# A change to a kernel

A Trainium2 kernel in raw Bass. Each change is traced through the code before it is run; then its result is given, and at the end why.

## The inputs

From the reference program:

~~~python
D_MODEL = 1024
BATCH = 1
SEQ = 1024
DEPTH = 1
D_MIX = 2 * D_MODEL
D_CONV = D_MIX // 2
D_LRU = D_MIX - D_CONV
CONV_GROUPS = 8
LRU_HEADS = 8
LRU_HEAD_DIM = D_LRU // LRU_HEADS
CONV_KERNEL = 31
SHORT_CONV = 4
LRU_C = 8.0
D_IN = 3 * D_CONV + 2 * D_LRU
EPS = 1e-6
GRID_W = 64
CTX_LEN = 256
N_MIXERS = 2
M_HEADS = 4
M_DV = D_MODEL // M_HEADS
M_DK = M_DV // 2
M_CHUNK = 128
M_PROJ = 2 * M_HEADS * M_DK + 2 * M_HEADS * M_DV + 4 * M_HEADS
F_GROUPS = 8
F_GROUP_DIM = D_MODEL // F_GROUPS
FFN_DIM = 2816
CONV_W = 3
_drawn_inputs = setup_inputs
def setup_inputs(seed=0):
    out = dict(first_inputs(seed))
    for name, value in second_inputs(seed + 1).items():
        if name != "x":
            out[name + "_2"] = value
    return out
def setup_inputs(seed=0):
    import zlib
    import numpy as np
    out = dict(_drawn_inputs(seed))
    spreads = {}
    factors = {'dw_b': 3.961,
     'cln_b': 6.651,
     'pw2_b': 3.675,
     'br': 8.0,
     'bi': 5.924,
     'ffn_conv_b_2': 7.823}
    for name, (base, spread) in spreads.items():
        noise = np.random.default_rng([zlib.crc32(name.encode()), seed]).standard_normal(out[name].shape)
        drawn = base * np.exp(spread * noise) if base else spread * noise
        out[name] = __import__('jax').numpy.asarray(drawn.astype(out[name].dtype))
    for name, factor in factors.items():
        out[name] = (out[name] * factor).astype(out[name].dtype)
    return out
~~~

## The kernel

This version passes the check below. Parts that the changes do not touch are left out, as marked.

~~~python
from contextlib import ExitStack
import concourse.bass as bass
from concourse import mybir
F32 = mybir.dt.float32
F32R = mybir.dt.float32r
ALU = mybir.AluOpType
ACT = mybir.ActivationFunctionType
ds = bass.ds
P = 128
EPS = 1e-6
BIG = 1e30
GRID = 64
def block_pair_kernel(nc, A, out):
    x, ctx = A["x"][0], A["ctx_2"][0]
    SEQ, D = x.shape
    CTX = ctx.shape[0]
    KD = D // P
    NT = SEQ // P
    NC = CTX // P
# ... lines 20 to 23 left out
    HEADS, DK, DV = 4, P, D // 4
    ALL = CTX + SEQ
    NCH = ALL // P
    HQ = HEADS * DK
# ... lines 28 to 32 left out
    VW = DV + 1
    O_PAIRS = (HQ // P + KD) // 2
    mod_w, w_in, pw2_w, w_out = A["mod_w"][0], A["w_in"][0], A["pw2_w"][0], A["w_out"][0]
    ada_w, m_in_w, m_out_w = A["ada_w_2"][0], A["m_in_w_2"][0], A["m_out_w_2"][0]
# ... lines 37 to 39 left out
    xT_d = dram("xT_d", [D, SEQ])
    ctxT_d = dram("ctxT_d", [D, CTX])
    cs_d = dram("cs_d", [D, SEQ])
    x2_d = dram("x2_d", [D, SEQ])
# ... lines 44 to 47 left out
    um_d = dram("um_d", [2, NCH, 2 * HEADS, P])
    v_d = dram("v_d", [NCH, P, D])
    act_d = dram("act_d", [FFN, SEQ])
    x3_d = dram("x3_d", [D, SEQ])
# ... lines 52 to 77 left out
    with ExitStack() as ctxs:
# ... lines 79 to 84 left out
        def share(total, *events):
            at_count = 0
            for name, n in events:
                shared[name] = (total, at_count)
                at_count += n
        share("x_high", ("xh_L1", KD), ("xh_G1", KD), ("xh_G2", KD), ("xh_G3", KD), ("xh_c", KD), ("xh_Gx", KD), ("xh_r", NT), ("xh_G6", 2 * KD), ("xh_G7", KF))
        share("x_low", ("xl_L1", KD), ("xl_G1", KD), ("xl_G2", KD), ("xl_G3", KD), ("xl_c", KD), ("xl_Gx", KD), ("xl_r", NT), ("xl_G6", 2 * KD), ("xl_G7", KF))
        share("dve_stage", *((n, 1) for n in ("stage_zero", "pv", "diag", "mod_ok", "pj", "sc_ok", "ln_diag", "n1_ms", "n1_diag", "n1_diag1", "n1_copy", "lf_sb", "rows_sb", "rec_zero", "h_rec0", "h_rec1", "n2_diag0", "n3_diag0", "n2_diag1", "n3_diag1", "n4_diag0", "n4_diag1")))
        share("pe_stage", *((n, 1) for n in ("c_ps", "stage_ps", "r_ps", "ctxT_ps", "mean_ps", "var_ps", "ln_r", "stat1_ps", "n1_r2", "n1_r1", *(f"{n}{h}" for h in range(2) for n in ("n2_ps", "n3_ps")), "n4_ps0", "n4_ps1")))
        share("act_stage", *((n, 1) for n in ("rms", "lam_e", "ctxn", "ln_sd", "n1_sd1", "n1_sd2", "f_e", "n2_sd0", "n3_sd0", "n2_sd1", "n3_sd1", "n4_sd0", "n4_sd1")))
        for a, b, n in (("xsh", "w_ok", KD), ("xsl", "va_ok", KD), ("i_ok", "kw_ok", KD), ("r_ok", "t_ps", KD), ("th_ok", "e_ok", KD),
                        ("m2", "q2_ok", KD), ("mult_ok", "d_ok", KD), ("lx_sb", "s_ps", KD), ("ls_sb", "den_ps", KD), ("a_ok", "num_ps", KD),
                        ("xT_sb", "hs_ok", NT)):
            share(f"{a}_then_{b}", (a, n), (b, 0))
        share("act_rows", ("side_tmp", (SIDE - 1) * (KD - 1)), ("ln_sq", KD), ("sq_ok", KD), ("ysq_ok", 2 * KD), ("zsq_ok", 3 * KD))
# ... lines 100 to 106 stand in the diff
        for n, name in enumerate(("g_in", "g_high", "g_low")):
            share(f"x_in{n}_then_v_out{n}", (f"x_in{n}", 16), (name, KD * (32 if n == 0 else 1)), (f"v_out{n}", 0))
        share("x_in3_then_v_bias_in", ("x_in3", 16), ("g_used", KD), ("v_bias_in", 0))
        for a, b, n in (("xT_ps", "v_ps", NT), ("h_t", "v_sb", KD)):
            share(f"{a}_then_{b}", (a, n), (b, 0))
        share("c_in_then_lf_out", ("c_in", 16), ("lf_out", 0))
        share("pool_stage", ("msum_zero", 1), ("pads_zero", 1))
        for v in range(2):
            share(f"pair_in{v}", (f"oq_in{v}", 16 * O_PAIRS), (f"q_in{v}", 0))
        for name, n in (("hi", 7), ("lo", 7), ("used", 7)):
            share(f"pair_{name}", (f"oq_{name}", n * O_PAIRS), (f"q_{name}", 0))
        share("pair_weight_sums", ("os_ok", 4 * O_PAIRS), ("s_ok", 0))
        share("pair_bank_sums", ("osum_ok", 7 * O_PAIRS), ("sum_ok", 0))
        share("pair_first_copy", ("opair_copy", O_PAIRS), ("pair_copy", 0))
        share("pair_token_high", ("tk_hi", 3 * KD // 2), ("t3_hi", KD // 2), ("xt_hi", 0))
        share("pair_token_low", ("tk_lo", 3 * KD // 2), ("xt_lo", 0))
        share("pair_token_sums", ("tk_sum", 3 * KD // 2), ("t3_sum", KD // 2), ("t3_lo", KD // 2), ("t23_add", 0))
        def ev(name):
            name = shared.get(name, (name, 0))[0]
            if name not in sems:
                sems[name] = sem(name)
            return sems[name]
# ... lines 129 to 132 left out
        def at(name, n):
            return ev(name), n + (1 if name in BEGIN_AT_ONE else shared.get(name, (name, 0))[1])
        with nc.sbuf_tensor("mod_tiles", [P, 2 * KD, SEQ], F32) as mod_t:
# ... lines 136 to 138 left out
        with nc.sbuf_tensor("ctx_memory", [P, 4 * SEQ], F32) as ctx_mem:
# ... lines 140 to 146 left out
        with nc.sbuf_tensor("combined_tokens", [P, 4, KD // 2, SEQ // 2], F32R) as CT:
# ... lines 148 to 178 left out
        T = [SCR[:, 0:SEQ], SCR[:, VP:VP + SEQ]] + [SCR[:, VP + LP + SEQ * n:VP + LP + SEQ * (n + 1)] for n in range(5)]
# ... lines 180 to 182 left out
        ls_t, sg_t, vc_t, th_t, cs_t = (b2[:, n * D:(n + 1) * D] for n in range(3, 8))
        ada_t = [b2[:, n * D:(n + 1) * D] for n in (3, 6, 7)]
        EARLY, LATE = 2, 4
        ada_acc = [(T[0], T[3]), (T[1], T[6])]
        side_t = [b2[:, n * D:(n + 1) * D] for n in range(3)] + [T[5]] + [b2[:, n * D:(n + 1) * D] for n in range(3)]
        gate_acc = ctx_mem[:, SEQ:2 * SEQ]
        def early_sums(n):
# ... lines 190 to 196 stand in the diff
        xsH = XCH[:].rearrange("p k t -> p (k t)")[:, 0:SEQ]
        xsL = XCL[:].rearrange("p k t -> p (k t)")[:, 0:SEQ]
# ... lines 199 to 205 left out
        LATE_PS = PS[2][:, SEQ // 2:SEQ // 2 + LATE * KD]
        cn = B1[:, 4:6, :].rearrange("p a (b t) -> p (a b) t", t=CTX)
        xs_t, r_t, i_t, a_t, msum_t = T[2:7]
        kctx = b1[:, 2 * ALL:2 * ALL + HQ // P * CTX].rearrange("p (h t) -> p h t", t=CTX)
        ctx_t = SCR[:, VP + LP + 3 * SEQ:].rearrange("p (c d) -> p c d", c=NC)
        HALF = SEQ // 2
# ... lines 212 to 218 left out
        H = [strips(mod_t[:, 0:KD, :], n) for n in range(4)] + [halves(ctx_mem[:, SEQ * n:SEQ * (n + 1)]) for n in range(4)]
# ... lines 220 to 273 left out
        def o_column(s):
            return HQ + 2 * P * s if s < K_PAIRS else 2 * HQ + D + 2 * P * (s - K_PAIRS)
# ... lines 276 to 288 left out
        M = []
        for d, flat in enumerate((b1, b2)):
# ... lines 291 to 296 left out
            loaded = [("q", HQ, HEADS), ("k", HQ, HEADS), ("U", HQ, HEADS), ("M", HQ, HEADS), ("va", HEADS * VW, HEADS)]
            n_loaded = sum(n for _, n, _ in loaded)
            m["slots"] = []
            second_slot = (2 * ALL, HQ)[d]
            for slot, (buf, off) in enumerate(((SCR, d * n_loaded), (flat, second_slot))):
                take(buf, off, *loaded)
                m["slots"].append({name: m[name] for name, _, _ in loaded} | {
# ... lines 304 to 316 left out
        def chunk_of(n, d):
            if isinstance(n, int):
                return n if d == 0 else (NC - 1 - n if n < NC else NC + NCH - 1 - n)
            return n if d == 0 else n * -1 + (NC + NCH - 1)
# ... lines 321 to 350 left out
        CX = Product(HQ // P, tiles=HQ // P + 1)
        Q_TILES, QK_TILES = HQ // P, 2 * HQ // P
# ... lines 353 to 360 left out
        K_PAIRS = (QK_TILES - Q_TILES) // 2
        DIRECT = [len(range(n, Q_TILES + 1, 2)) for n in range(2)]
        PAIR = GxG.T % 2
        STORES = [n + O_PAIRS for n in DIRECT]
        v_bias = T[6]
        v_stage = [b1[:, 2 * ALL + LATE * D + HALF * n:2 * ALL + LATE * D + HALF * (n + 1)] for n in range(3)]
# ... lines 367 to 375 left out
        KT_BANK = G5.T % 2
        assert KT_BANK == H_PS[0]
        KT, QK = PS[KT_BANK][:, 0:HQ], PS[1 - KT_BANK][:, 0:HQ]
        DC = [PS[b][:, HALF:HALF + VW] for b in (KT_BANK, 1 - KT_BANK)]
# ... lines 380 to 412 left out
        def bc(a, n):
            return a.rearrange("p (h o) -> p h o", o=1).to_broadcast([a.shape[0], a.shape[1], n])
        def recurrence(eng, prepare, heads, readout=None):
# ... lines 416 to 420 left out
            assert NC == 2 and NT % 2 == 0
# ... lines 422 to 428 left out
        def is_final(x):
# ... lines 430 to 435 stand in the diff
        block = ctxs.enter_context(nc.Block())
        @block.sync
        def _(sp):
# ... lines 439 to 447 left out
            def l1_load(U):
                if U < 2 * KD:
                    unit(U, U % 2, cols_of(w_in, 0, KD, (1 - U % 2) * D + P * (U // 2)))
# ... lines 451 to 453 left out
                unit(U, U % 2, cols_of(w_in, 0, KD, part * D + P * i))
# ... lines 455 to 459 left out
            def ada_load(n):
# ... lines 461 to 463 left out
                w, c = (mod_w, 2 * D) if h == 0 else (ada_w, D * (h - 1))
                sp.dma_start(ada_t[n % 3], w[P * k:P * (k + 1), c:c + D]).then_inc(ev(f"ada_in{n % 3}"), 16)
            for t in range(2 * KD):
                k, c = t % KD, (D, 0)[t // KD]
                sp.dma_start(mod_t[:, t, :], mod_w[P * k:P * (k + 1), c:c + D]).then_inc(ev(f"mod_in{t // 2}"), 16)
            l1_load(0)
            l1_load(1)
            for q in range(KD):
                sp.wait_ge(*at(f"mod_in{q}", 32))
# ... lines 473 to 483 left out
            for U in range(4, 2 * KD):
                l1_load(U)
                for n in range(3 + 4 * (U - 4), min(3 + 4 * (U - 3), (1 + EARLY) * KD)):
# ... lines 487 to 504 left out
            def cs_load(t, s, i):
                sp.wait_ge(*at(f"cs_free{s}", i))
                sp.dma_start(T[s], cs_d[ds(P * t, P), :]).then_inc(ev(f"cs_in{s}"), 16)
            sp.wait_ge(*at("cs_out", 16 * KD))
            sp.wait_ge(*at("xl_G1", KD))
            sp.wait_ge(*at("conv_ok", KD))
# ... lines 511 to 527 stand in the diff
            sp.wait_ge(*at("xl_G3", KD))
            sp.dma_start(cn, ctxT_d.rearrange("(k p) t -> p k t", p=P)).then_inc(ev("ctx_in"), 16)
# ... lines 530 to 538 left out
            def proj_unit(t):
                slot = (GxG.U + t) % 2
                if t >= V_FIRST:
                    (_, half), u = V_PASSES[(t - V_FIRST) // 4], (t - V_FIRST) % 4
                    rows, c = V_STEP * P * u, 2 * HQ + HALF * half
# ... lines 544 to 547 left out
            def proj_store(e):
                s = e % 2
                sp.wait_ge(*at("proj_sb", e + 1))
                dst, src = (gates_d, stage[s][P - 4 * HEADS:P, :]) if e == 0 else \
                    (qkvo_d[NC:NCH, :, e - 1, :].rearrange("c p t -> p c t"), stage[s][:, CTX:ALL].rearrange("p (c t) -> p c t", t=P))
                sp.dma_start(dst, src).then_inc(ev(f"proj_out{s}"), 16)
# ... lines 554 to 559 left out
            for t in range(CX.n):
                unit(CX.U + t, (CX.U + t) % 2, cols_of(m_in_w, 0, KD, HQ + P * t))
# ... lines 562 to 564 left out
            for c in range(NC):
# ... lines 566 to 580 left out
            sp.wait_ge(*at("kctx_out", 16 * NC))
            sp.dma_start(RI[0:HEADS, :], gates_d[0:HEADS, :]).then_inc(ev("rows_in"), 16)
            sp.dma_start(UN[0][32:32 + HEADS, :], gates_d[2 * HEADS:3 * HEADS, :]).then_inc(ev("rows_in"), 16)
            sp.dma_start(v_bias, A["m_in_b_2"][0][2 * HQ:2 * HQ + D].rearrange("(o n) -> o n", o=1).to_broadcast([P, D])).then_inc(ev("v_bias_in"), 16)
# ... lines 585 to 596 left out
            def rows_store():
                sp.wait_ge(*at("rows_sb", 1))
                for q, (f, b) in enumerate(zip(RQ, UN)):
                    for d, r in enumerate((f[0:HEADS, :], b[32:32 + HEADS, :])):
                        row = (2 * q + d) * HEADS
                        dst, src = (rows_d[row:row + HEADS, :], r) if q < 3 else \
                            (um_d[d][:, (q - 3) * HEADS:(q - 2) * HEADS, :].rearrange("c h t -> h c t"), r.rearrange("h (c t) -> h c t", t=P))
# ... lines 604 to 610 stand in the diff
                sp.dma_start(m["va"][:, :, 0:DV], v_d[c].rearrange("p (h e) -> p h e", h=HEADS)).then_inc(ev(f"chunk_in{d}{slot}"), 16)
                n_rows = 2 * HEADS if outputs else HEADS
                sp.dma_start(m["UM" if outputs else "U"], um_d[d, c, 0:n_rows].rearrange("(o h) t -> o h t", o=1).to_broadcast([P, n_rows, P])).then_inc(ev(f"chunk_in{d}{slot}"), 16)
# ... lines 614 to 633 left out
            def gate_load(n):
                sp.dma_start(by_block(H_GATE[n]), qkvo_d[NC + ORDER[n], :, GATE_ROW // P - KD:GATE_ROW // P, :].rearrange("p (a b) t -> p a b t", a=2)).then_inc(ev(f"o_in{n % 4}"), 16)
            pair_load(0)
            v_store(3)
            for s in range(O_PAIRS):
# ... lines 639 to 641 left out
                        sp.wait_ge(*at(f"v_out{n}", 16 * len(range(n, NCH * 2, 3))))
                    sp.dma_start(ROWS, rows_d[0:NCOL, :]).then_inc(ev("gate_rows_in"), 16)
# ... lines 644 to 662 stand in the diff
                half_unit(t)
            sp.wait_ge(*at("hs_ok", NT))
# ... lines 665 to 700 left out
            def act_load(n):
                if n >= KD + 4:
                    sp.wait_ge(*at("xl_G7", n - 3))
                sp.dma_start(act_in_t[n % 4], act_d[n * P:(n + 1) * P, :]).then_inc(ev(f"act_in{n % 4}"), 16)
# ... lines 705 to 736 left out
        def _(pool):
# ... lines 738 to 744 left out
            nc.gpsimd.memset(avg[:], 1.0 / D).then_inc(step.sem, 1)
# ... lines 746 to 783 left out
            for j in range(KD):
# ... lines 785 to 794 left out
                if j == KD - 3:
                    pool.wait_ge(*at("ada_used", EARLY))
# ... lines 797 to 828 left out
            for u in range(2, KD + 1):
                low(G1.U + u, (G1.U + u) % 2)
# ... lines 831 to 837 stand in the diff
            low_tiles(CX)
            low_tiles(GxG)
# ... lines 840 to 854 left out
            for q in range(7 * O_PAIRS):
# ... lines 856 to 859 left out
                elif i in (5, 6) and 0 < s < O_PAIRS - 1:
                    for n in range(2 * i - 10, 2 * i - 8):
# ... lines 862 to 874 stand in the diff
                t, q = H[n].rearrange("p a (b e) -> p a b e", b=2), slice(HEADS * n, HEADS * (n + 1))
                tt(t, t, small[:, 5, q].rearrange("p (a b e) -> p a b e", a=2, e=1).to_broadcast([P, 2, 2, DV]), ALU.mult).then_inc(ev("hn_ok"), 1)
# ... lines 877 to 935 left out
            for q in range(LAST_Q):
# ... lines 937 to 940 left out
                elif 6 <= q <= 9:
                    weight_sum(1, q - 6)
                elif i in (5, 6) and 0 < s < PAIRS - 1:
# ... lines 944 to 965 left out
        def _(act):
# ... lines 967 to 1006 left out
            f(small[:, 1, 0:NT + NC], small[:, 0, 0:NT + NC], ACT.Sqrt, scale=1.0 / D, bias=eps[:]).then_inc(ev("rms"), 1)
# ... lines 1008 to 1057 left out
            def side_init(j):
# ... lines 1059 to 1062 left out
                f(side_t[j][:, 0:d], bias.to_broadcast([P, d]), ACT.Copy).then_inc(ev("side_init"), 1)
# ... lines 1064 to 1151 left out
            act.wait_ge(*at("ada_summed", early_sums((1 + EARLY) * KD)))
# ... lines 1153 to 1177 left out
            for k in range(KD):
# ... lines 1179 to 1181 left out
                if k >= 2:
                    act.wait_ge(*at("xl_G2", k - 1))
# ... lines 1184 to 1226 left out
            def proj(e, bias, ctx=False):
# ... lines 1228 to 1230 left out
                act.wait_ge(*at(f"proj_out{s}", 8 * e - 8 * s))
                if ctx:
                    step.sig(f(stage[s][:, 0:CTX], PS[2 + s][:, 0:CTX], ACT.Identity, bias=bias))
                step.sig(f(stage[s][:, CTX:ALL], PS[b][:], ACT.Identity, bias=bias))
                step.wait()
# ... lines 1236 to 1243 stand in the diff
            for t in range(1, Q_TILES + 1):
                if t >= 2:
# ... lines 1246 to 1278 left out
            def o_finish(s, v):
                act.wait_ge(*at("osum_ok", SUMS * s + (4, 7)[v]))
                row = stage[v][:, CTX:ALL]
                if s < K_PAIRS:
                    c = Q_TILES + 2 * s + v
                    step.link(f(row, row, ACT.Identity, bias=pcol("m_in_b", c)))
                else:
                    t = 2 * (s - K_PAIRS) + v
# ... lines 1287 to 1289 left out
                act.dma_start(qkvo_d[NC:NCH, :, c, :].rearrange("c p t -> p c t"), row.rearrange("p (c t) -> p c t", t=P)).then_inc(ev(f"proj_out{v}"), 16)
# ... lines 1291 to 1313 left out
            act.wait_ge(*at("oq_used", 7 * O_PAIRS))
            high_at(G5.U, 0)
# ... lines 1316 to 1324 stand in the diff
                    ins = f(m["M"][:, h, :], m["M"][:, h, :], ACT.Exp, scale=-1.0, bias=gate_col(COLS, 0, n, d)[:, h:h + 1])
                ins.then_inc(ev("e_ok"), 1)
# ... lines 1327 to 1488 left out
            def down_high(g, first, end):
                for k in range(first, end):
# ... lines 1491 to 1493 left out
                    else:
                        act.wait_ge(*at(f"act_in{n % 4}", 16 * (n // 4 - KD // 4 + 1)))
# ... lines 1496 to 1588 left out
        def _(pe):
            mm = nc.tensor.matmul
            def product(ps, w, kc, X, n, ready=None, before=0, release=None, narrow=None):
                XHt, XLt = X
                step_n = min(n, 512)
# ... lines 1594 to 1684 left out
            def scale_tile(k):
                pe.wait_ge(*at(f"mod_in{k // 2}", 32))
# ... lines 1687 to 1697 left out
            for c in range(NC):
# ... lines 1699 to 1709 left out
            def gate_column(step_n):
                if step_n % 2 == 0 and step_n // 2 < KD:
                    c = step_n // 2
                    mm(PS[2][:, 2 * EARLY * KD + c:2 * EARLY * KD + c + 1], gate_acc[:, c * P:(c + 1) * P], ones[:], start=True, stop=True)
            def ada_column(h, step_n):
                if step_n < 2 * KD:
                    n, acc = 2 * KD * h + step_n, ada_acc[h][step_n % 2]
                    c = step_n // 2
                    ins = mm(PS[2][:, n:n + 1], acc[:, c * P:(c + 1) * P], ones[:], start=True, stop=True)
                    if step_n == 2 * KD - 1:
# ... lines 1720 to 1737 left out
            for U in range(2, 2 * KD):
                if U == 9:
                    pe.wait_ge(*at("ada_summed", early_sums((1 + EARLY) * KD)))
# ... lines 1741 to 1767 left out
            for t in range(2, KD):
# ... lines 1769 to 1772 left out
                elif t == KD - 2:
                    pe.wait_ge(*at("ln_sum", KD - 1))
                    token_sums(PS[3], T[5], event="var_ps")
                elif t == KD - 1:
                    pe.wait_ge(*at("ln_diag", 1))
                    stat(PS[3], T[6], event="ln_r")
                b = (G1.T + t) % 2
# ... lines 1780 to 1788 stand in the diff
            group(G2, release="x_used_G2", opened=True, narrow=late_columns)
            group(G3, "xl_G3")
# ... lines 1791 to 1818 left out
            def v_block(n, c, U, u):
                if u == 0:
                    if n >= 8:
                        pe.wait_ge(*at("v_sb", n - 7))
                    elif n >= 4:
# ... lines 1824 to 1826 left out
            def v_pass(p, blocks):
                for u in range(4):
# ... lines 1829 to 1831 left out
                    for kk in range(V_STEP):
                        k = V_STEP * u + kk
                        for i, c in enumerate(blocks):
                            if k == 0:
                                v_block(V_BLOCKS * p + i, c, U, u)
                            X_H, X_L, t0 = (XCH, XCL, P * c) if c < NC else (XH, XL, P * (c - NC))
# ... lines 1838 to 1844 left out
            def o_product(s, i):
# ... lines 1846 to 1862 left out
                elif s == 0 and i == 6:
# ... lines 1864 to 1868 left out
            for s in range(O_PAIRS):
# ... lines 1870 to 1873 left out
                        last = nc.tensor.transpose(COLS_BANK[:, NCOL * c:NCOL * (c + 1)], ROWS[:, P * c:P * (c + 1)], ident[0:NCOL, 0:NCOL])
                    last.then_inc(ev("cols_ps"), 1)
# ... lines 1876 to 1884 stand in the diff
                if not is_final(x):
                    if x:
# ... lines 1887 to 1890 left out
                if seq:
# ... lines 1892 to 1894 left out
                        pe.wait_ge(*at("osum_ok", SUMS * O_PAIRS))
                    for h in range(HEADS):
# ... lines 1897 to 1904 stand in the diff
                        pe.wait_ge(*at("num_free", HEADS * (y - 1) + h + 1))
                    mm(num_bank(h), w["p"][:, h, :], m["va"][:, h, :], start=True, stop=False)
                    mm(num_bank(h), w["q2"][:, h, :], w["C"][:, h, :], start=False, stop=True).then_inc(ev("num_ps"), 1)
                def update(h):
# ... lines 1909 to 1913 left out
                    mm(DC[h % 2], w["kw"][:, h, :], m["va"][:, h, :], start=True, stop=True).then_inc(ev("dc_ps"), 1)
# ... lines 1915 to 1932 left out
            def read_transposes(n):
# ... lines 1934 to 1938 left out
                elif n == 1:
                    pe.wait_ge(*at("p_ok", 2 * NT))
                elif n == 2:
                    pe.wait_ge(*at("yT_ok", 1))
                elif n in (3, 4):
# ... lines 1944 to 2003 left out
            for t in range(2, 2 * KD):
# ... lines 2005 to 2009 left out
                elif t == KD + 1:
# ... lines 2011 to 2141 left out
        def _(dve):
# ... lines 2143 to 2166 left out
            def mod_sum(q, n):
                o, k = (T[4], T[0])[q], BY_DVE[q][n]
                t = KD * q + k
                dve.wait_ge(*at(f"mod_in{t // 2}", 32))
# ... lines 2171 to 2280 left out
            def add_product(acc, w, k, v, out=None):
                if k == 0:
                    return V.tensor_scalar(acc, w, CA[:, 0, 2 + v:3 + v], None, ALU.mult)
                return V.scalar_tensor_tensor(out=acc if out is None else out, in0=w, scalar=CA[:, k, 2 + v:3 + v], in1=acc, op0=ALU.mult, op1=ALU.add)
            def gate_sum():
                for n in range(KD):
                    dve.wait_ge(*at(f"ada_in{n % 3}", 16 * (n // 3 + 1)))
# ... lines 2288 to 2293 left out
            def ada_sum(h):
                for k in range(KD):
                    n = KD * (h + 1) + k
                    dve.wait_ge(*at(f"ada_in{n % 3}", 16 * (n // 3 + 1)))
                    for v in range(2):
                        dve.wait_ge(*at("ada_summed", max(early_sums(n) + v - 1, KD)))
                        add_product(PS[2 + v][:], ada_t[n % 3], k, v, ada_acc[h][v] if k == KD - 1 else None).then_inc(ev("ada_summed"), 1)
# ... lines 2301 to 2311 left out
            for h in range(EARLY):
                ada_sum(h)
            dve.wait_ge(*at("ada_summed", early_sums((1 + EARLY) * KD)))
            conv_steps(0, CONV_AT[0])
            dve.wait_ge(*at("ada_used", EARLY))
            step.link(V.tensor_tensor(MOD[:, 2 * KD:3 * KD], PS[2][:, 2 * EARLY * KD:(2 * EARLY + 1) * KD], pvec("mod_b", 3 * KD)[:, 2 * KD:3 * KD], ALU.add))
            step.link(V.tensor_scalar(SC[:, 1, :], MOD[:, 2 * KD:3 * KD], 1.0, None, ALU.add))
            V.tensor_copy(ADA[:, 0:EARLY * KD, :], PS[2][:, 0:2 * EARLY * KD].rearrange("p (c t) -> p c t", t=2)).then_inc(ev("ada_sb"), 1)
# ... lines 2320 to 2344 left out
            ready = EARLY * KD
# ... lines 2346 to 2348 left out
            stt = V.scalar_tensor_tensor
            step.link(stt(out=SC[:, 4, :], in0=ADA[:, KD:2 * KD, 1], scalar=1.0, in1=pvec("pre_mix_g_2", KD), op0=ALU.add, op1=ALU.mult))
            step.link(stt(out=SC[:, 5, :], in0=ADA[:, KD:2 * KD, 0], scalar=1.0, in1=pvec("pre_mix_g_2", KD), op0=ALU.add, op1=ALU.mult))
# ... lines 2352 to 2370 left out
            def ln_low(k):
                dve.wait_ge(*at("xh_G2", k + 1))
                V.tensor_tensor(XL[:, k, :], T[2 + k % 2], XH[:, k, :].bitcast(F32), ALU.subtract).then_inc(ev("xl_G2"), 1)
# ... lines 2374 to 2396 left out
            def g2(t, s, i, ps, tk):
                dve.wait_ge(*at(f"cs_in{s}", 16 * i + 16))
                stt(out=B1[:, ds(t, 1), :].rearrange("p a t -> p (a t)"), in0=ps[:], scalar=pcol("pw2_b", t), in1=T[s],
# ... lines 2400 to 2403 left out
            dve.wait_ge(*at("xl_G2", KD))
            def g2_tile(t):
                b = (G2.T + t) % 2
                dve.wait_ge(unit_used, G2.U + t + 3)
                g2(t, t % 2, t // 2, PS[b], taken[b])
# ... lines 2409 to 2416 stand in the diff
                late_sums(sum(LATE_AFTER[:t]), sum(LATE_AFTER[:t + 1]))
            def g3_low(first, end):
# ... lines 2419 to 2428 left out
            step.link(stt(out=SC[:, 7, :], in0=ADA[:, 4 * KD:5 * KD, 0], scalar=1.0, in1=pvec("pre_ffn_g_2", KD), op0=ALU.add, op1=ALU.mult))
            step.link(V.tensor_tensor(SC[:, 8, :], ADA[:, 5 * KD:6 * KD, 0], pvec("post_ffn_g_2", KD), ALU.mult))
            def g3(t, s, i, ps, tk):
# ... lines 2432 to 2435 left out
                stt(out=row, in0=T[2], scalar=SC[:, 1, :][:, ds(t, 1)], in1=T[s], op0=ALU.mult, op1=ALU.add).then_inc(ev("x1_ok"), 1)
                dve.wait_ge(*at("x1_ok", t + 1))
                dve.sem_inc(ev(f"res_free{s}"), 1)
            def x1_sums(t, s, i, ps, tk):
# ... lines 2440 to 2443 left out
                stt(out=T[6], in0=T[3], scalar=SC[:, 2, :][:, ds(t, 1)], in1=T[6], op0=ALU.mult, op1=ALU.add).then_inc(ev("ssq_ok"), 1)
# ... lines 2445 to 2463 left out
            step.link(V.tensor_scalar(small[:, 3, 0:2 * NT], small[:, 4, 0:2 * NT], float(D), None, ALU.mult))
            for dst, q, event in ((T[6], 1, "n1_diag"), (T[3], 0, "n1_diag1")):
                V.tensor_tensor(dst.rearrange("p (c t) -> p c t", t=P), ident[:].rearrange("p (o t) -> p o t", o=1).to_broadcast([P, NT, P]),
                                bc(small[:, 3, NT * q:NT * (q + 1)], P), ALU.mult).then_inc(ev(event), 1)
            dve.wait_ge(*at("n1_r2", 1))
            def x_low(k):
                dve.wait_ge(*at("xh_Gx", k + 1))
                stt(out=XL[:, k, :], in0=T[4 + k % 2], scalar=ADA[:, k, 0:1], in1=XH[:, k, :].bitcast(F32), op0=ALU.add, op1=ALU.subtract).then_inc(ev("xl_Gx"), 1)
            for k in range(KD):
                if k >= 2:
                    dve.wait_ge(*at("xl_Gx", k - 1))
                stt(out=T[4 + k % 2], in0=B2[:, k, :], scalar=SC[:, 5, k:k + 1], in1=PS[3][:], op0=ALU.mult, op1=ALU.mult).then_inc(ev("x2n"), 1)
# ... lines 2476 to 2483 left out
            for k in range(KD):
                stt(out=B2[:, k, :], in0=B2[:, k, :], scalar=pcol("final_g", k), in1=T[0], op0=ALU.mult, op1=ALU.mult).then_inc(ev("x2_sb"), 1)
# ... lines 2486 to 2529 left out
            stt(out=LS[:, 0, :], in0=LS[:, 0, :], scalar=0.0, in1=LS[:, 4, :], op0=ALU.min, op1=ALU.subtract).then_inc(ev("lf_sb"), 1)
# ... lines 2531 to 2551 left out
            step.link(V.tensor_tensor(by_chunk(RO), by_chunk(RI), by_chunk(RM)[:, :, P - 1:P].to_broadcast([36, NCH, P]), ALU.subtract))
            step.link(V.tensor_tensor(by_chunk(RZ), bc(mprev[:], P), by_chunk(RM), ALU.subtract))
            def bank_sum_pair(s, n):
                i = (1, 4, 3, 5, 6, 3, 2)[n]
                dve.wait_ge(*at("oq_used", 7 * s + max(i, (1, 4, 4, 5, 6, 6, 6)[n]) + 1))
                if n == 0:
                    dve.wait_ge(*at("opair_copy", s + 1))
                    dve.wait_ge(*at("proj_out0", 16 * (DIRECT[0] + s)))
                else:
                    dve.wait_ge(*at("osum_ok", SUMS * s + (0, 1, 2, 3, 3, 5, 5)[n]))
                if n == 5:
                    dve.wait_ge(*at("proj_out1", 16 * (DIRECT[1] + s)))
# ... lines 2564 to 2602 left out
            def zero_state():
                for d in range(2):
                    step.link(V.memset(M[d]["C"], 0.0))
                    for m in M[d]["slots"]:
                        step.link(V.memset(m["va"][:, :, DV:VW], 1.0))
                dve.sem_inc(ev("rec_zero"), 1)
            for s in range(O_PAIRS):
                for n in range(SUMS if s < O_PAIRS - 1 else 5):
# ... lines 2611 to 2613 left out
                    elif s == O_PAIRS - 1 and n == 1:
                        zero_state()
# ... lines 2616 to 2623 stand in the diff
                if x == 0:
                    for h in range(5, SUMS):
                        bank_sum_pair(O_PAIRS - 1, h)
                if seq:
                    dve.wait_ge(*at("s_ps", y + 1))
                    dve.wait_ge(*at("e_ok", y + 1))
                    V.tensor_tensor(w["p"], QK.rearrange("p (h n) -> p h n", h=HEADS), m["M"], ALU.mult).then_inc(ev("p_ok"), 1)
            def heads(k, slot, d, seq):
                n, x, j, y = indices(k, slot, d)
                final, add = is_final(x), seq and j >= NT // 2
                last = P - 1 if d == 0 else 0
# ... lines 2635 to 2641 stand in the diff
                    for h in range(2):
                        update(h)
                if seq:
# ... lines 2645 to 2648 left out
                    step.link(stt(out=r, in0=DEN, scalar=-1.0, in1=gate_col(ECOL, 0, n, d), op0=ALU.mult, op1=ALU.max))
# ... lines 2650 to 2654 left out
                if add:
# ... lines 2656 to 2658 left out
                    for h in range(HEADS):
                        stt(out=head(q, h), in0=num_bank(h)[:, 0:DV], scalar=rec_t[d][:, h:h + 1], in1=head(q, h),
                            op0=ALU.mult, op1=ALU.add).then_inc(ev("num_free"), 1)
                if not final:
                    dve.wait_ge(*at("c_ok", HEADS * x + HEADS))
                    dve.sem_inc(ev(f"chunk_free{d}"), 1)
# ... lines 2665 to 2671 left out
            def read_norm(n):
# ... lines 2673 to 2678 left out
                V.tensor_tensor(t, t, small[:, 5, q].rearrange("p (a b e) -> p a b e", a=2, e=1).to_broadcast([P, 2, 2, DV]), ALU.mult).then_inc(ev("hn_ok"), 1)
# ... lines 2680 to 2704 left out
            def half_norms(h):
# ... lines 2706 to 2708 left out
                for k in range(KD):
                    y, x3 = part(B1[:, k, :], h), part(B2[:, k, :], h)
                    step.link(V.tensor_tensor(y, y, PS[2][:, HALF:SEQ], ALU.mult))
                    stt(out=x3, in0=y, scalar=SC[:, 6, k:k + 1], in1=x3, op0=ALU.mult, op1=ALU.add).then_inc(ev(f"x3_sb{h}"), 1)
                half_reciprocal("n3", PS[3], part(T[4], 1), h)
                dve.wait_ge(*at(f"x3_sb{h}", KD))
                def h2_low(k):
                    dve.wait_ge(*at("xh_G6", KD * h + k + 1))
                    stt(out=part(XL[:, k, :], h), in0=part(B1[:, k, :], h), scalar=ADA[:, 3 * KD + k, 0:1], in1=part(XH[:, k, :], h).bitcast(F32),
                        op0=ALU.add, op1=ALU.subtract).then_inc(ev("xl_G6"), 1)
                for k in range(KD):
                    stt(out=part(B1[:, k, :], h), in0=part(B2[:, k, :], h), scalar=SC[:, 7, k:k + 1], in1=PS[3][:, HALF:SEQ], op0=ALU.mult, op1=ALU.mult).then_inc(ev(f"h2_t{h}"), 1)
# ... lines 2721 to 2731 left out
            def tok_low(i, k):
# ... lines 2733 to 2737 left out
                elif i == 4:
                    ins = stt(out=L_t[:, k, :], in0=tok(k + HK, 1), scalar=ADA[:, 3 * KD + HK + k, 0:1], in1=high, op0=ALU.add, op1=ALU.subtract)
                else:
                    ins = stt(out=L_t[:, k, :], in0=tok(k, 1), scalar=BD[:, k:k + 1], in1=high, op0=ALU.add, op1=ALU.subtract)
                ins.then_inc(ev("xt_lo"), 1)
            def conv_sides(c, n):
# ... lines 2744 to 2746 left out
                def sides(g, t):
                    step.link(stt(out=rows(t)[:, :, 1:GRID], in0=rows(g)[:, :, 0:GRID - 1], scalar=pcol("ffn_conv_w", c),
# ... lines 2749 to 2880 left out
~~~

## The check

Each version is built for the chip and then run in the instruction-level simulator with its race detector on. The run must end, and the outputs must be finite and agree with the reference within bounds. A version can fail by a data race, a semaphore race, a deadlock, NaN or inf, wrong values, a read of memory that it has not written, or a refusal by the build. The simulator fills memory that was never written with NaN and refuses most reads of bytes that still belong to an earlier tile.

## Change 1, to the kernel above

~~~diff
--- before.py
+++ after.py
@@ -100,7 +100,7 @@
         share("dve_rows", ("side_read", KD - 1), ("ln_sub", KD), ("ln_sum", KD - 1), ("ln_t", KD), ("yconv_ok", KD), ("x1_ok", KD),
               ("x2n", KD), ("x2_sb", KD), *((f"{n}{h}", KD) for h in range(2) for n in ("x3_sb", "h2_t")))
         for n in range(4):
-            share(f"tile_in{n}", (f"mod_in{n}", 32), (f"ada_in{n}", 16 * KD if n < 3 else 0), (f"late_in{n}", 16 * len(range(n, 4 * KD, 3)) if n < 3 else 0), (f"act_in{n}", 0))
+            share(f"tile_in{n}", (f"mod_in{n}", 32), (f"ada_in{n}", 16 * KD if n < 3 else 0), (f"late_in{n}", 16 * len(range(n, 4 * KD, 5))), (f"act_in{n}", 0))
         for s in range(2):
             share(f"cs_tile_in{s}", (f"mod_in{4 + s}", 32), (f"cs_in{s}", 0))
             share(f"res_tile_in{s}", (f"mod_in{6 + s}", 32), (f"res_in{s}", 0))
@@ -190,7 +190,7 @@
             return n if n <= KD else 2 * n - KD
         side_tmp = (T[4], T[2])
         late_acc = ctx_mem[:, 0:LATE * D]
-        late_t = (T[2], T[3], T[5])
+        late_t = T[2:7]
         LATE_AFTER = (5, 5, 6, 6, 5, 5)
         lru_out = [b2[:, n * D:(n + 1) * D] for n in (4, 5, 0, 1, 2)] + [T[0], T[1], T[3]]
         sq_t = (T[2], T[3], T[4])
@@ -430,6 +430,19 @@
             return isinstance(x, int) and x >= 2 * NCH - 2
         def place_of(j, d):
             return ORDER.index(j if d == 0 else NT - 1 - j)
+        def slot_of(n):
+            return 0 if n == 0 else (n + 1) % 2
+        def loaded(n):
+            return 64 * (n >= 0) + 48 * ((n - 1) // 2) if slot_of(n) == 0 else 48 * (n // 2)
+        CONTEXT_U = [ctx_mem[:, HQ * d:HQ * (d + 1)].rearrange("p (h t) -> p h t", h=HEADS) for d in range(2)]
+        def chunk(n, d):
+            if n == 1:
+                return M[1 - d]["slots"][0] | {"U": CONTEXT_U[d]}
+            return M[d]["slots"][slot_of(n)]
+        def landed_chunk(n, d):
+            if n <= 1:
+                return at(f"chunk_in{(d + n) % 2}0", 48 + 16 * n)
+            return at(f"chunk_in{d}{slot_of(n)}", loaded(n))
         def indices(k, slot, d):
             n, x = 2 * k + slot, 4 * k + (2 * slot + d)
             return n, x, n + -NC, x + -2 * NC
@@ -511,17 +524,17 @@
             def late_load(n):
                 if n == 0:
                     sp.wait_ge(*at("xl_G2", KD))
-                elif n >= 3:
-                    sp.wait_ge(*at("late_summed", n - 2))
+                elif n >= 5:
+                    sp.wait_ge(*at("late_summed", n - 4))
                 h, k = divmod(n, KD)
-                sp.dma_start(late_t[n % 3], ada_w[P * k:P * (k + 1), D * (EARLY + h):D * (EARLY + h + 1)]).then_inc(ev(f"late_in{n % 3}"), 16)
+                sp.dma_start(late_t[n % 5], ada_w[P * k:P * (k + 1), D * (EARLY + h):D * (EARLY + h + 1)]).then_inc(ev(f"late_in{n % 5}"), 16)
             n_late = 0
             for t in range(KD):
                 unit(G2.U + t, t % 2, cols_of(pw2_w, 0, KD, P * t))
-                cs_load(t, t % 2, t // 2)
                 for n in range(n_late, n_late + (LATE_AFTER[t - 2] if t >= 2 else 0)):
                     late_load(n)
                     n_late += 1
+                cs_load(t, t % 2, t // 2)
             for s in range(2):
                 unit(G3.U + s, s, cols_of(w_out, 0, KD, s * P))
             sp.wait_ge(*at("ctxT_out", 16))
@@ -604,7 +617,10 @@
                         sp.dma_start(dst, src).then_inc(ev("rows_out"), 16)
             def chunk_load(n, d, slot, outputs=True):
                 m = M[d]["slots"][slot]
-                if n >= 2:
+                if n == 3:
+                    for other in range(2):
+                        sp.wait_ge(*at(f"chunk_free{other}", 2))
+                elif n > 3:
                     sp.wait_ge(*at(f"chunk_free{d}", n - 1))
                 c = chunk_of(n, d)
                 sp.dma_start(m["qk" if outputs else "k"], qkvo_d[c, :, 0 if outputs else Q_TILES:QK_TILES, :]).then_inc(ev(f"chunk_in{d}{slot}"), 16)
@@ -644,19 +660,20 @@
                 elif s == 2:
                     for d in range(2):
                         chunk_load(0, d, 0, False)
-                    chunk_load(1, 0, 1, False)
+                    for o in range(2):
+                        sp.wait_ge(*at(f"proj_out{o}", 16 * (DIRECT[o] + K_PAIRS)))
+                    chunk_load(2, 0, 1)
             sp.wait_ge(*at("oq_used", 7 * (O_PAIRS - 1) + 4))
-            chunk_load(1, 1, 1, False)
-            for s in range(2):
-                sp.wait_ge(*at(f"proj_out{s}", 16 * (DIRECT[s] + K_PAIRS)))
-            for n in range(2, 4):
-                for d in range(2):
-                    chunk_load(n, d, n % 2)
+            for d in range(2):
+                sp.dma_start(CONTEXT_U[d], um_d[d, chunk_of(1, d), 0:HEADS].rearrange("(o h) t -> o h t", o=1).to_broadcast([P, HEADS, P])).then_inc(ev(f"chunk_in{1 - d}0"), 16)
+            chunk_load(2, 1, 1)
+            for d in range(2):
+                chunk_load(3, d, slot_of(3))
             for s in range(2):
                 sp.wait_ge(*at(f"proj_out{s}", 16 * STORES[s]))
             for n in range(4, NCH):
                 for d in range(2):
-                    chunk_load(n, d, n % 2)
+                    chunk_load(n, d, slot_of(n))
                 if n > 4 and n - 5 < 4:
                     gate_load(n - 5)
             for t in range(2, 4):
@@ -831,7 +848,7 @@
                 if u == 2:
                     conv_sum(KD - 1)
             low_tiles(G2)
-            pool.wait_ge(*at("xl_G2", KD))
+            pool.wait_ge(*at("late_summed", LATE * KD))
             nc.gpsimd.memset(T[4], 0.0).then_inc(ev("ssq_ok"), 1)
             nc.gpsimd.memset(T[6], 0.0).then_inc(ev("ssq_ok"), 1)
             low_tiles(G3)
@@ -862,13 +879,13 @@
                         o_weight_sum(s + 1, n)
             low(G5.U, G5.U % 2)
             def q2(j, d, slot):
-                m = M[d]["slots"][slot]
+                m = chunk(j + NC, d)
                 pool.wait_ge(*at("w_ok", 2 * j + (2 * NC + d + 1)))
                 pool.wait_ge(*at("dc_ps", HEADS * 2 * j + HEADS * (2 * NC + d - 1)))
                 tt(M[d]["q2"], m["q"], m["U"], ALU.mult).then_inc(ev("q2_ok"), 1)
             def masked(j, d, slot):
-                M_t = M[d]["slots"][slot]["M"]
-                pool.wait_ge(*at(f"chunk_in{d}{slot}", 48 * ((j + NC) // 2) + 48))
+                M_t = chunk(j + NC, d)["M"]
+                pool.wait_ge(*landed_chunk(j + NC, d))
                 tt(M_t, M_t, mask[d][:].rearrange("p (o t) -> p o t", o=1).to_broadcast([P, HEADS, P]), ALU.add).then_inc(ev("d_ok"), 1)
             def read_norm(n):
                 pool.wait_ge(*at(f"h_rec{n // 2}", 1))
@@ -1236,8 +1253,8 @@
                 act.sem_inc(taken[b], 1)
                 act.sem_inc(ev("proj_sb"), 1)
             def context_weights(n, d):
-                U = M[d]["slots"][n]["U"]
-                act.wait_ge(*at(f"chunk_in{d}{n}", 48))
+                U = chunk(n, d)["U"]
+                act.wait_ge(*landed_chunk(n, d))
                 f(U, U, ACT.Exp).then_inc(ev("w_ok"), 1)
             high_at(GxG.U + 2, 0)
             proj(0, pcol("gate_b"), True)
@@ -1316,9 +1333,9 @@
             def weights(k, slot, d, seq):
                 if not seq:
                     return
-                m = M[d]["slots"][slot]
                 n, x, j, y = indices(k, slot, d)
-                act.wait_ge(*at(f"chunk_in{d}{slot}", 48 * k + 48))
+                m = chunk(n, d)
+                act.wait_ge(*landed_chunk(n, d))
                 f(m["U"], m["U"], ACT.Exp).then_inc(ev("w_ok"), 1)
                 act.wait_ge(*at("d_ok", y + 1))
                 for h in range(HEADS):
@@ -1780,9 +1797,9 @@
                 tile(G1.U + t, (G1.U + t) % 2, PS[b], taken[b], (G1.T + t) // 2, release="x_used_G1" if t == KD - 1 else None)
             opening(G2, "xl_G2", 3)
             def late_columns(step_n):
-                if step_n == 0:
+                if step_n == 6:
                     pe.wait_ge(*at("late_summed", LATE * KD))
-                for c in range(2 * step_n, min(2 * step_n + 2, LATE * KD)):
+                for c in range(max(2 * step_n - 12, 0), min(2 * step_n - 10, LATE * KD)):
                     ins = mm(LATE_PS[:, c:c + 1], late_acc[:, c * P:(c + 1) * P], ones[:], start=True, stop=True)
                     if c == LATE * KD - 1:
                         ins.then_inc(ev("late_ps"), 1)
@@ -1876,9 +1893,9 @@
                 for i in range(7):
                     o_product(s, i)
             def scores(k, slot, d, seq):
-                m = M[d]["slots"][slot]
                 n, x, j, y = indices(k, slot, d)
-                pe.wait_ge(*at(f"chunk_in{d}{slot}", 48 * k + 48))
+                m = chunk(n, d)
+                pe.wait_ge(*landed_chunk(n, d))
                 if x == 0:
                     pe.wait_ge(*at("cols_sb", 1))
                     pe.wait_ge(*at("osum_ok", SUMS * (O_PAIRS - 1) + 4))
@@ -1897,8 +1914,8 @@
                         last = mm(QK[:, h * P:(h + 1) * P], m["k"][:, h, :], m["q"][:, h, :], start=True, stop=True)
                     last.then_inc(ev("s_ps"), 1)
             def heads(k, slot, d, seq):
-                m, w = M[d]["slots"][slot], M[d]
                 n, x, j, y = indices(k, slot, d)
+                m, w = chunk(n, d), M[d]
                 final = is_final(x)
                 def outputs(h):
                     if y:
@@ -2409,8 +2426,8 @@
             def late_sums(first, end):
                 for n in range(first, end):
                     h, k = divmod(n, KD)
-                    dve.wait_ge(*at(f"late_in{n % 3}", 16 * (n // 3 + 1)))
-                    add_product(late_acc[:, D * h:D * (h + 1)], late_t[n % 3], k, 0).then_inc(ev("late_summed"), 1)
+                    dve.wait_ge(*at(f"late_in{n % 5}", 16 * (n // 5 + 1)))
+                    add_product(late_acc[:, D * h:D * (h + 1)], late_t[n % 5], k, 0).then_inc(ev("late_summed"), 1)
                     dve.wait_ge(*at("late_summed", n + 1))
             for t in range(KD - 2):
                 g2_tile(t)
@@ -2616,8 +2633,8 @@
             dve.wait_ge(*at("ecol", 1))
             step.link(V.tensor_scalar(ECOL[:, :, 0:2 * HEADS], ECOL[:, :, 0:2 * HEADS], float(DK) ** 0.5, None, ALU.mult))
             def weigh(k, slot, d, seq):
-                m, w = M[d]["slots"][slot], M[d]
                 n, x, j, y = indices(k, slot, d)
+                m, w = chunk(n, d), M[d]
                 if not is_final(x):
                     dve.wait_ge(*at("t_ps", x + 1))
                     V.tensor_tensor(w["kw"], KT.rearrange("p (h n) -> p h n", h=HEADS), bc(gate_col(ECOL, 1, n, d), P), ALU.mult).then_inc(ev("kw_ok"), 1)
@@ -2635,7 +2652,7 @@
                 def update(h):
                     dve.wait_ge(*at("dc_ps", HEADS * x + (h + 1)))
                     C = M[d]["C"][:, h, :]
-                    stt(out=C, in0=C, scalar=M[d]["slots"][slot]["U"][:, h, last:last + 1], in1=DC[h % 2],
+                    stt(out=C, in0=C, scalar=chunk(n, d)["U"][:, h, last:last + 1], in1=DC[h % 2],
                         op0=ALU.mult, op1=ALU.add).then_inc(ev("c_ok"), 1)
                 if not final:
                     dve.wait_ge(*at("w_ok", x + 1))
~~~

### Trace

1. Hunks in order.
- `share`: `late_in0..3` totals now use stride 5.
- `late_t`: five tiles, `T[2:7]`.
- New helpers `slot_of`, `loaded`, `CONTEXT_U` (`ctx_mem` columns 0..1023), `chunk`, `landed_chunk`.
- SP late loads: modulo 5, with `cs_load` after them.
- `chunk_load`: new waits for n == 3.
- SP: chunk 2 goes to slot 1 early, the chunk 1 loads disappear, and `CONTEXT_U` is loaded.
- Pool: the memsets of T[4] and T[6] wait on `late_summed`.
- Pool, ACT, PE, DVE: operands come from `chunk`; the `chunk_in` waits on Pool, ACT and PE come from `landed_chunk`.
- PE `late_columns` starts at step 6. DVE `late_sums` uses modulo 5.

2. Late counts. `range(n, 32, 5)` has 7, 7, 6, 6, 6 members for n = 0..4. `tile_in3` becomes 32 + 0 + 96, so `act_in3` starts at 128. `late_in4` is in no share, so `ev` makes one new semaphore under its own name, base 0. The Trainium skill's overview gives 256 semaphores per core; the kernel's total cannot be formed from the printed lines.

3. Slot reuse. Load n waits `late_summed >= n - 4`, meaning sum n-5 on the same tile is done. Load 5 waits 1 (sum 0 read T[2]); load 31 waits 27 (sum 26, same slot 1). DVE waits `16 * (n // 5 + 1)`: 16 for n = 0, 64 for n = 17, 112 for n = 31. Each tile has one load in flight, so no increments mix.

4. Do the late loads now block the `cs` rows? `LATE_AFTER` sums to 5, 10, 16, 22, 27, 32.
- t=2 issues 0..4 with no sum wait, then cs 2.
- t=3 needs at most sum 4, done after `g2_tile(0)`.
- t=4 needs `late_summed` 11 (sum 10), after `g2_tile(2)`, which needs cs 2 and `unit_used` for unit 2. Both are issued already.
- t=5 needs sum 16, after `g2_tile(3)`: cs 3 and unit 3 are issued.
- t=6 needs sum 21, same tile.
- t=7 needs sum 26, after `g2_tile(4)`: cs 4 and unit 4 are issued.
No cycle appears here.

5. T[4] and T[6]. Loads 2 and 4 come after load 0's `xl_G2 >= KD`, the gate that the old Pool memsets used. Those memsets now wait `late_summed >= 32`, after every read of the tiles. Pool has finished `low_tiles(G2)` by then, and the last sums follow `g2_tile(5)`, which needs units only through G2.U+5. Pool therefore does not hold back its own wait.

6. `late_columns`. Step 6 does columns 0, 1 and step 21 does 30, 31 with `late_ps`. Twenty-two narrow steps are needed where sixteen sufficed. The body of `product` is left out, so the step count cannot be read. Three partial products over KD = 8 would give 24, but that is an inference.

7. Chunk mapping. `chunk_of(0,1)` is 1 = `chunk_of(1,0)`, and `chunk_of(1,1)` is 0 = `chunk_of(0,0)`. The other direction's slot 0 thus holds the right k and va. U depends on direction, and `CONTEXT_U[d]` reads `um_d[d, chunk_of(1, d), 0:HEADS]`, which is correct. Chunk 1 reads no q or M. `update` takes its scalar from the same dictionary. Tests such as `if y:` and `j >= NT // 2` indicate Python integers, so list indexing works. The name `loaded` replaces the old list after `n_loaded` and `take` have used it.

8. Counts. `chunk_in{d}0`: 48 after chunk 0, 64 after the other direction's `CONTEXT_U`, 112 at n = 3, 160 at n = 5, 256 at n = 9. `loaded(3)` = 64 + 48, and `loaded(9)` = 64 + 192. Slot 1: `loaded(2)` = 48 and `loaded(4)` = 96. All agree.

9. Reuse. n = 3 overwrites slot 0 of d, last used by chunk 0 of d and chunk 1 of 1-d; both `chunk_free` counters are waited to 2. n = 4 replaces chunk 2 after 3; n = 9 replaces chunk 7 after 8. DVE increments after waiting for its state updates, which follow PE's `dc_ps`. x = 4 needs only chunk 2, already issued, so the new two-way wait needs nothing beyond x = 3.

10. Early chunk 2. K_PAIRS = 2 and DIRECT = 3, 2, so the waits are 80 and 64, covering direct q and paired k. DVE waits for earlier stores before reusing the staging rows. The v stores are waited at the preceding stage. M[0] slot 1 spans b1 columns 2560..5635; its q part overlaps `kctx`, whose stores were waited with `kctx_out`. M[1] slot 1 now writes q and M at b2 512..1023 and 2048..2559 once `oq_used` is 39. Other users of those columns are left out.

11. `CONTEXT_U` memory. It overlaps H[4]. Its last read is the x = 3 update. Output starts at x = 4, and DVE waits `c_ok` for x = 3 before going on, so an H[4] write fed by a later reciprocal is ordered. Old `late_acc` contents are long used. Anything else in `ctx_mem` during the O pairs is left out.

12. Can the 48 wait be met by the wrong transfer? SP adds 16 for `CONTEXT_U` without waiting for chunk 0's three transfers. The Trainium skill's DMA page warns that two DMAs in flight on one semaphore can satisfy a count early. Safety could come from a consumer's `>= 48` wait that precedes `oq_used` 39 through ACT's weight preparation. `context_weights(0, d)` has that wait, but its call site is left out. If `context_weights(0, d)` is called late and nothing else orders chunk 0's transfers before `CONTEXT_U`, k + va + `CONTEXT_U` could make 48.

13. Conversely, `context_weights(1, 0)` once needed a load issued at s == 2, and now needs one issued after `oq_used` 39. If ACT calls it before preparing the last pair, ACT, PE and SP form a cycle. That call site is also left out. With chunk 0 early and chunk 1 at the end, both concerns close.

14. Weighing. The printed counts, mapping and reuse agree throughout, and no certain fault is shown. The riskiest access is `CONTEXT_U` sharing `chunk_in{1-d}0`. Its count closes in `landed_chunk` at 48 and 64, while its ordering depends on unseen ACT calls. A semaphore race is the leading alternative, then a deadlock. The forecast leans narrowly to a pass.

Verdict before the run: it passes the check (chance of passing: 56 in 100).

### Result

The version passed the check. It also gave the right result on a Trainium2 chip.

## Why change 1 passed

A near version failed with a data race:

~~~text
RaceCondition: Single-core race (core 0)
READ(ctx_memory) without proper synchronization with prior op WRITE(ctx_memory) that updates chunk_in10 to 64, but this READ only waited on chunk_in10 >= 48. The prior op is SDMA packets on HWDGE queue of SP (qSPDynamicHW) engines 0,1,2,3,4,5,6,7,8,9,10,11,12,13,14,15 (#305 on engine 0).
Prior Instruction I-674 :  SP DMACopy wait:S[pair_used]>=39 out=[dt.float32@ctx_memory_set:[[4096, 128], [1, 512]]] in=[dt.float32@um_d_set+1024:[[0, 128], [1, 512]]] queue=qSPDynamicHW mode=Copy oob_is_err=True cce_op=AluOpType.bypass single_packet=False ant_dge_precooked=True  update:S[chunk_in10]+=16
[cut]
~~~

From that version to this one (the hunks that bear on the fault; 6 others are left out):

~~~diff
--- before.py
+++ after.py
@@ -441,5 +441,7 @@
             return M[d]["slots"][slot_of(n)]
         def landed_chunk(n, d):
-            return at(f"chunk_in{1 - d if n == 1 else d}{slot_of(n)}", loaded(0 if n == 1 else n))
+            if n <= 1:
+                return at(f"chunk_in{(d + n) % 2}0", 48 + 16 * n)
+            return at(f"chunk_in{d}{slot_of(n)}", loaded(n))
         def indices(k, slot, d):
             n, x = 2 * k + slot, 4 * k + (2 * slot + d)
~~~

The easiest place to break was the context-only chunk 1. Its `U` now lies in `ctx_mem`, while its k and va are the other direction's slot 0, and one semaphore, `chunk_in{1-d}0`, counts both. Chunk 0's three transfers bring it to 48 and the `CONTEXT_U` transfer to 64. The line `return at(f"chunk_in{(d + n) % 2}0", 48 + 16 * n)` gives `chunk_in10 >= 64` for n = 1, d = 0, so the read follows the fourth transfer.

The near version used `loaded(0 if n == 1 else n)`, so for n = 1 it did not wait for the fourth transfer. Its message names a write to `ctx_memory` columns 0..511 from `um_d_set+1024`. That is `CONTEXT_U[0]` from chunk 1, which raises `chunk_in10` to 64, against a read that waited only for 48. The printed formula gives `loaded(0)` = 64 - 48 = 16. Where the reported 48 came from is not printed; both values are below 64.

The deciding rule comes from code and message: where no other wait covers the consumed transfer, the wait must reach the count to which that transfer brings the semaphore. The Trainium skill adds that intermediate DMA counts do not say which bytes landed. Six hunks of the near diff are left out, so only the printed one can be compared with the message. The passing version also ran correctly on the chip.

The trace in hindsight. Step 8 decided it, with 48, 64, 112, 160 and 256 recounted correctly, together with step 7's mapping. Step 8 did not remark that `loaded(0)` would be 16, which this version never uses.

The run settles step 13's possible cycle. It also settles, for the race detector, step 12's worry that three of four increments could meet 48; the chip run agrees but proves no ordering. Steps 12 and 13 rested on the left-out call sites of `context_weights`. Step 6's 24 was a marked guess about `product`; the pass shows the narrow steps reach far enough. Step 10 left open other users of the `b2` columns, and step 11 other users of `ctx_mem`; no race was reported on either.

To carry over. When a transfer is added to a semaphore that already counts other loads, compute each consumer's threshold for the smallest indices, and check that it is at least the total including the last transfer that consumer reads.
